# A change to a kernel

A Trainium2 kernel in raw Bass. Each change is traced through the code before it is run; then its result is given, and at the end why.

## The inputs

From the reference program:

~~~python
D_MODEL = 1024
BATCH = 1
SEQ = 1024
DEPTH = 1
HEAD_DIM = 64
N_SWA_HEADS = 8
N_SWA_KV = 2
WINDOW = 128
BLOCK = 128
N_DSA_HEADS = 4
N_IDX_HEADS = 4
IDX_DIM = 64
TOPK_MAX = 256
N_MEM_HEADS = 4
MEM_LEN = 256
N_BRANCH = 3
D_FF = 4 * D_MODEL
ROPE_THETA = 10000.0
EPS = 1e-6
SWA_WIDTH = N_SWA_HEADS * HEAD_DIM
SWA_KV_WIDTH = N_SWA_KV * HEAD_DIM
DSA_WIDTH = N_DSA_HEADS * HEAD_DIM
MEM_WIDTH = N_MEM_HEADS * HEAD_DIM
IN_SPLITS = (SWA_WIDTH, SWA_KV_WIDTH, SWA_KV_WIDTH,
             DSA_WIDTH, HEAD_DIM, HEAD_DIM,
             N_IDX_HEADS * IDX_DIM, IDX_DIM, N_IDX_HEADS,
             MEM_WIDTH, N_BRANCH * D_MODEL)
D_IN = sum(IN_SPLITS)
D_MIX = D_MODEL
D_MLSTM = D_MIX // 2
D_POOL = D_MIX - D_MLSTM
N_MLSTM_HEADS = 4
HEAD_DIM_2 = D_MLSTM // N_MLSTM_HEADS
POOL_WINDOWS = (2, 4, 8, 16)
N_POOL_GROUPS = len(POOL_WINDOWS)
POOL_GROUP_DIM = D_POOL // N_POOL_GROUPS
N_DIRS = 2
N_GATE_COLS = N_DIRS * 2 * N_MLSTM_HEADS
D_FF_2 = 4 * D_MODEL
CHUNK = 128
def setup_inputs(seed=0):
    out = dict(first_inputs(seed))
    for name, value in second_inputs(seed + 1).items():
        if name != "x":
            out[name + "_2"] = value
    return out
def setup_inputs(seed=0):
    import zlib
    import numpy as np
    out = dict(_drawn_inputs(seed))
    spreads = {}
    factors = {'g_mix': 5.251,
     'b_gate': 8.0,
     'sinks': 33.816,
     'g_mem': 8.0,
     'g_mlp': 2.777,
     'b_igate_2': 41.58,
     'g_head_2': 5.01}
    for name, (base, spread) in spreads.items():
        noise = np.random.default_rng([zlib.crc32(name.encode()), seed]).standard_normal(out[name].shape)
        drawn = base * np.exp(spread * noise) if base else spread * noise
        out[name] = __import__('jax').numpy.asarray(drawn.astype(out[name].dtype))
    for name, factor in factors.items():
        out[name] = (out[name] * factor).astype(out[name].dtype)
    return out
~~~

## The kernel

This version passes the check below. Parts that the changes do not touch are left out, as marked.

~~~python
import numpy as np
import concourse.bass as bass
from concourse import mybir
from collections import namedtuple
from contextlib import ExitStack
def build(nc, a, out):
    f32, f32r, i32 = mybir.dt.float32, mybir.dt.float32r, mybir.dt.int32
    ALU = mybir.AluOpType
    ACT = mybir.ActivationFunctionType
    AX = mybir.AxisListType
    ds = bass.ds
    P = 128
    S, D = 1024, 1024
# ... lines 14 to 33 left out
    mod_d = nc.dram_tensor("mod_scratch", (48, P), f32).ap()
# ... lines 35 to 39 left out
    with ctx:
        BASE = (nc.sbuf_base + 31) // 32 * 32
        def at(name, shape, dt, offset):
            return nc.alloc_sbuf_tensor_at(name, shape, dt, offset=BASE + offset)
# ... lines 44 to 50 left out
        SLOT = 32768
        s0, s1, s2, s3 = [SLOT0 + i * SLOT for i in range(4)]
# ... lines 53 to 66 left out
        cols = misc("cols", [P, P])
# ... lines 68 to 78 left out
        modc = misc("modc", [P, 48])
        cact = misc("cact", [P, 8])
# ... lines 81 to 87 left out
        one = misc("one", [P, 1])
        amod = misc("amod", [P, 16])
# ... lines 90 to 95 left out
        c_gmix, c_gmem, c_bgate, c_gmlp, c_gmix2, c_gffn2, c_ghead, c_pool, c_c = \
            0, 8, 16, 40, 48, 56, 64, 68, 72
        c_ada = 80
        NV = 128
        hT = [act_pair("hT0", s0), act_pair("hT1", s1)]
        xin = at("xin", [P, NT, D], f32, s2)
        q_sT = at("q_sT", [P, 4, S], f32, s2)
        k_sT = at("k_sT", [P, 2, S], f32, s2 + 16384)
        q_mT = at("q_mT", [P, 2, 4, 512], f32, 2 * CH)[:, :, :, 256:512].rearrange("p c k q -> p (c k) q")
        q_iT = [at(f"q_iT{h}", [P, S], f32r, s2 + 4096 * h if h < 3 else s3 + 10240) for h in range(4)]
        k_iT = [at("k_iT_hi", [P, S], f32r, mcur[0] - 4096), at("k_iT_lo", [P, S], f32r, s3)]
        q_dT = at("q_dT", [P, 2, S], f32, s2 + 24576)
        v_s = at("v_s", [P, NT, P], f32, s3)
        k_dT = at("k_dT", [P, S], f32, s3 + 4096)
# ... lines 110 to 143 left out
            (s3, s3 + 2048, s3 + 14336, s3 + 16384, mcur[0] - 4096, mcur[0] - 2048))]
        oT = [act_pair("oT0", s0), act_pair("oT1", s1)]
# ... lines 146 to 151 stand in the diff
        lpart = at("local_part", [P, 8, 512], f32, s3)
        xs = at("xs", [P, NT, D], f32, s0)
        xn = at("xn", [P, NT, D], f32, s1)
        junk1 = at("junk1", [P, D], f32, s1 + 28672)
# ... lines 156 to 162 left out
        hq = {p: (at(f"hq{p}_hi", [P, 4, HALF], f32r, o), at(f"hq{p}_lo", [P, 4, HALF], f32r, o + 8192))
              for p, o in ((1, s2), (2, s2 + 16384), (3, s3), (6, s3 + 16384), (5, s1), (7, s1 + 16384), (4, s0))}
        ft = [at(f"hfull{i}", [P, 4, HALF], f32, 8192 * i) for i in range(4)]
        stg = [at("hidden0", [P, 8, HALF], f32, 8192), at("hidden1", [P, 8, HALF], f32, s0 + 16384)]
# ... lines 167 to 170 left out
        RING = (s3 + 16384, s1, s1 + 16384)
# ... lines 172 to 176 left out
        qhT = at("qhT", [P, 4, S], f32, s0)
        khT = at("khT", [P, 4, S], f32, s0 + 16384)
        vx = at("vx", [P, NT, 4, P + 1], f32, s1)
        PADDED = S + 16
        up = at("up", [P, PADDED], f32, s1 + 16544)
        tp = [at("pool_a", [P, PADDED], f32, s1 + 20704), at("pool_b", [P, PADDED], f32, s1 + 24864)]
        yb = [(at(f"yb{i}_hi", [P, 512], f32r, s1 + 20704 + 4160 * i),
               at(f"yb{i}_lo", [P, 512], f32r, s1 + 22752 + 4160 * i)) for i in range(2)]
        wp = at("wp", [P, 4, P], f32, s1 + 29536)
        rg, rbb, rcm, rrev0, rtmp0 = [at("row_" + n, [8, S], f32, s0 + 4096 * i)
                                      for i, n in enumerate(("g", "b", "cm", "cm_rev0", "tmp0"))]
        ogst = [at(f"ogate_stage{i}", [P, 512], f32, s0 + 20480 + 2048 * i) for i in range(2)]
        hjunk = at("head_junk", [P, P], f32, mcur[0] - 4096 + 3072)
        grow = at("gate_rows", [16, S], f32, s0 + 28672)
        gsel = at("gate_sel", [16, 4, 8], f32, mcur[0] - 4096 + 2848)
        sel8a = at("sel8a", [8, 8, P], f32, s0 + 24576)
        eb = [at(f"row_spread{i}", [P, 512], f32, s2 + 24576 + 2048 * i) for i in range(4)]
        hsum = [at("hsum0", [P, 4, 512], f32, s2 + 8192), at("hsum1", [P, 4, 512], f32, s3 + 8192)]
        Cx = at("Cx", [P, 2, 4, P + 1], f32, s1 + 16544)
        vw = at("vw", [P, 2, 4, P + 1], f32, s1 + 20704)
        Nx = at("Nx", [P, 2, 4, P + 1], f32, s1 + 24864)
# ... lines 198 to 205 left out
        sg = at("sg", [P, 2, 512], f32, s1 + 16544)
        yv = at("yv", [P, 2, 512], f32, s1 + 20640)
        yT = [act_pair("yT0", s2), act_pair("yT1", s3)]
        bank = [ctx.enter_context(nc.psum_tensor(f"bank{i}", [P, 512], f32)) for i in range(8)]
        XB = bank[4:]
# ... lines 211 to 215 left out
        vec_in, mem_in, mask_made, ident_made, ifr_made = [sem(n) for n in
            ("vec_in", "mem_in", "mask_made", "ident_made", "ifr_made")]
        x_in = [sem(f"x_in{i}") for i in range(4)]
        n_ss, n_v, n_sq, n_xn, n_tr, n_hi, n_lo = [sem("norm_" + n) for n in
            ("sums", "inv", "sqrt", "xn", "tr", "hi", "lo")]
        pos_f, cols_tr, cols_ok = sem("pos_f"), sem("cols_tr"), sem("cols_ok")
        tab_r, tab_s = sem("tab_r"), sem("tab_s")
        r_ab, r_q, r_tr, r_ev, qm_mm, qm_ev = [sem(n) for n in ("rope_ab", "rope_q", "rope_tr", "rope_ev", "qm_mm", "qm_ev")]
        at_sc, at_s, at_mx, at_ex, at_p, at_tr, at_pt, at_pv, at_oh, at_ol = [sem("at_" + n) for n in
            ("sc", "s", "mx", "ex", "p", "tr", "pt", "pv", "oh", "ol")]
# ... lines 226 to 231 left out
        d_sc, d_s, d_mx, d_ex, d_p, d_tr, d_pt, d_pv, d_oh, d_ol = [sem("dsa_" + n) for n in
            ("sc", "s", "mx", "ex", "p", "tr", "pt", "pv", "oh", "ol")]
        sel_done, sel_neg = sem("sel_done"), sem("sel_neg")
        g_one = sem("held_gate")
        ada_in, ada_s, ada_mm, ada_e, ada_ok = [sem("ada_in0"), sem("ada_in1")], sem("ada_sum"), sem("ada_mm"), sem("ada_e"), sem("ada_ok")
        o_in = sem("o_in")
        row_in, x_gain, x_kept = sem("row_in"), sem("x_gain"), sem("x_kept")
        n_mod, n_mod2 = sem("norm_mod"), sem("norm_mod_odd")
        so_out = [sem("so_out0"), sem("so_out1")]
        wp_in, p_in, p_mix, p_mm, p_hi, p_lo, p_out = [sem("pool_" + n) for n in
            ("w", "in", "mix", "mm", "hi", "lo", "out")]
        gb_in, c_made, vx_one, l_g2, l_rev, l_tr, l_rows, l_e, l_l, l_mp, l_colt, l_colj, l_col, l_ec, l_ce = [
            sem("lstm_" + n) for n in ("gb", "const", "one", "g2", "rev", "tr", "rows", "e", "l", "mp", "colt", "colj",
# ... lines 245 to 250 left out
        y_sq, y_v, y_rt, y_n, y_tr, y_v2, y_hi, y_lo = [sem("y_" + n) for n in
            ("sq", "v", "rt", "n", "tr", "v2", "hi", "lo")]
        yb_in, x2_in = [[sem(f"{n}{i}") for i in range(2)] for n in ("yb_in", "x2_in")]
        y_sg = [sem("y_sg0"), sem("y_sg1")]
        gt_x, mod_out = sem("gt_x"), sem("mod_out")
# ... lines 256 to 260 left out
        Late = namedtuple("Late", "sem base")
        u_in, ho_c, ho_s = [Late(xs_in[0], 80), Late(xs_in[1], 48)], [Late(s, 384) for s in g_out], [Late(s, 64) for s in st_in]
# ... lines 263 to 268 stand in the diff
        a_hi, a_lo, b_hi, b_lo, b_s = [Late(s, 32) for s in (tk_cand, tk_sign, d_s, d_ex, d_p)]
        st_done, bk_done = Late(d_tr, 48), Late(d_pt, 48)
        ev, f_r, f_gt = Late(d_sc, 16), Late(d_pv, 16), Late(gt_x, 16)
        w1 = a["w_in"][0]
        def kpieces(w, col, width):
            return [w[k * P:(k + 1) * P, col:col + width] for k in range(8)]
# ... lines 275 to 298 left out
        C_V, C_G, C_O, C_U, C_K, C_QH, C_OUT2 = 15, 16, 17, 18, 19, 20, 21
# ... lines 300 to 321 left out
        TARGET = {1: (0, 0), 2: (0, 0), 5: (1, 1), 6: (0, 1), 3: (0, 1), 7: (1, 1), 4: (1, 0)}
        SUMMED = {5: 0, 6: 8, 7: 16, 4: 24}
# ... lines 324 to 334 stand in the diff
            return {1: (), 2: (), 5: (), 6: (), 7: (1, 2, 5, 6, 7)}.get(p, (p,))
# ... lines 336 to 361 left out
        FIRST = [kpieces(a["w_mem_kv"][0], 0, 512), kpieces(w1, 0, 512), kpieces(w1, 512, 512),
                 kpieces(w1, 1476, 256), kpieces(w1, 1024, 452)]
# ... lines 364 to 367 left out
        def _(sp):
            def load_chunk(c, pieces, which=None):
                for p in which or range(len(pieces)):
                    src = pieces[p]
                    if 8 * c + p >= NRAW:
                        sp.wait_ge(w_lo, 8 * c + p - NRAW + 1)
                    sp.dma_start(raw[:, p % NRAW, 0:src.shape[1]], src).then_inc(w_in[p % NRAW], 16)
            sp.dma_start(memx[:, :, :], mem_v).then_inc(mem_in, 16)
            for j in range(4):
# ... lines 377 to 379 left out
                for name, row, n in (("g_mix", c_gmix, 8), ("g_mem", c_gmem, 8), ("b_gate", c_bgate, 24),
                                     ("g_mlp", c_gmlp, 8), ("g_mix_2", c_gmix2, 8), ("g_ffn_2", c_gffn2, 8),
                                     ("g_head_2", c_ghead, 4), ("pool_scale_2", c_pool, 4), ("c_2", c_c, 8),
                                     ("b_ada_2", c_ada, 48)):
# ... lines 384 to 388 left out
            for c, pieces in enumerate(FIRST):
                load_chunk(c, pieces)
# ... lines 391 to 397 left out
            load_chunk(C_PS, wide(a["w_proj_swa"][0], 0))
# ... lines 399 to 424 left out
            def local_gate(j):
                if j >= 4:
                    sp.wait_ge(l_part, j - 3)
                sp.dma_start(late[:, 2 + j % 4, :], gates_d[j * P:(j + 1) * P, HALF:S]).then_inc(lo_in[j % 4], 16)
            def other_gates(j):
                if j >= 3:
                    sp.wait_ge(st_lo, 8 + j - 2)
                elif j:
                    sp.wait_ge(l_part, 4 + 2 * j)
                sp.dma_start(late[:, 2 * (j % 3):2 * (j % 3) + 2, :], gates_d[:, HALF:S]
                             .rearrange("(b k p) q -> p b k q", b=3, p=P)[:, 1:3, j, :]).then_inc(la_in[j % 3], 16)
            out_pieces = [kpieces(a["w_out"][0], 0, 512)[k] for k in OUT_K]
# ... lines 437 to 452 left out
            load_chunk(C_OUT + 1, kpieces(a["w_out"][0], 512, 512))
# ... lines 454 to 462 left out
            def ff_loads(k, raw_after, x0, win, wout):
                units = win.rearrange("(k p) (u f) -> u p k f", p=P, f=256)
                rows = wout.rearrange("(v e g p) n -> v g p e n", e=2, g=2, p=P)
                def ada_load(q):
                    if q >= 2:
                        sp.wait_ge(ada_s, q - 1)
                    n, kk = q // 8, q % 8
                    sp.dma_start(adab[q % 2][:, :], a["w_ada_2"][0][kk * P:(kk + 1) * P, n * 512:(n + 1) * 512])\
                        .then_inc(ada_in[q % 2], 16)
# ... lines 472 to 483 left out
                if k == 0:
                    ada_load(0)
# ... lines 486 to 494 stand in the diff
                        hidden_out(k, u, False)
# ... lines 496 to 508 left out
                def b_load(s):
# ... lines 510 to 524 left out
                    sp.dma_start(o, rows[v, g][:, :, n:n + 512]).then_inc(b_in[s % 4].sem, 16)
                for s in range(NS):
# ... lines 527 to 531 left out
                    if 3 <= s < 11:
                        if s == 3:
                            sp.wait_ge(made.sem, made.base + NP * (k + 1))
                        elif s == 7:
# ... lines 536 to 539 left out
            win2 = a["w_in_2"][0]
            load_chunk(C_V, kpieces(win2, 1024, 512))
            load_chunk(C_G, kpieces(win2, 2048, P))
# ... lines 543 to 552 stand in the diff
            load_chunk(C_K, kpieces(win2, 512, 512))
            load_chunk(C_QH, kpieces(win2, 0, 512))
            load_chunk(C_OUT2, kpieces(a["w_out_2"][0], 0, 512))
# ... lines 556 to 567 left out
            load_chunk(C_OUT2 + 1, kpieces(a["w_out_2"][0], 512, 512), range(NRAW))
# ... lines 569 to 574 left out
            sp.wait_ge(x_kept, 16 * 8)
# ... lines 576 to 588 left out
            load_chunk(C_OUT2 + 1, kpieces(a["w_out_2"][0], 512, 512), range(NRAW, 8))
# ... lines 590 to 596 left out
        def _(pool):
            nc.gpsimd.memset(ident[:, :], 0.0).then_inc(ident_made, 1)
            nc.gpsimd.memset(smask[:, :], 0.0).then_inc(mask_made, 1)
            pool.wait_ge(ident_made, 1)
            nc.gpsimd.affine_select(out=ident[:, :], in_=ident[:, :], compare_op=ALU.not_equal, fill=1.0, base=0,
                                    pattern=[[-1, P]], channel_multiplier=1).then_inc(ident_made, 1)
            pool.wait_ge(mask_made, 1)
            nc.gpsimd.affine_select(out=smask[:, 0:P], in_=smask[:, 0:P], compare_op=ALU.is_gt, fill=-BIG, base=0,
                                    pattern=[[1, P]], channel_multiplier=-1).then_inc(mask_made, 1)
            nc.gpsimd.affine_select(out=smask[:, P:2 * P], in_=smask[:, P:2 * P], compare_op=ALU.is_ge, fill=-BIG,
                                    base=0, pattern=[[-1, P]], channel_multiplier=1).then_inc(mask_made, 1)
# ... lines 608 to 612 left out
            def rotate(r, o, h0, n, m, dup):
                A, B = [v[r % 2][:, :].rearrange("p (h u) -> p h u", u=HD) for v in (ra, rb)]
                for lo, op in ((0, ALU.subtract), (32, ALU.add)):
                    x = A[:, h0:h0 + n, lo:lo + 32]
                    y = B[:, h0:h0 + n, 32 - lo:64 - lo]
# ... lines 618 to 651 left out
            def split_lo(c, par):
                for p in range(8):
                    pool.wait_ge(w_hi, 8 * c + p + 1)
                    nc.gpsimd.tensor_tensor(W[par][1][:, p, :], raw[:, p % NRAW, :], W[par][0][:, p, :].bitcast(f32),
                                            ALU.subtract).then_inc(w_lo, 1)
# ... lines 657 to 670 left out
            def mod_row(k):
                return mod_d.rearrange("(s r) c -> s (r c)", r=8)[k:k + 1, :]
# ... lines 673 to 726 left out
            def ff_b_sums(k):
                for p in (5, 6, 7, 4):
                    for v in range(8):
# ... lines 730 to 733 left out
                        pool.wait_ge(b_in[s % 4].sem, b_in[s % 4].base + 16 * (B_COUNT[52 + s % 4] * k + B_COUNT[s]))
                        if p != 7:
# ... lines 736 to 747 stand in the diff
                with nc.allow_non_contiguous_dma(reason="eight numbers"):
# ... lines 749 to 756 stand in the diff
                nc.gpsimd.affine_select(out=o[:, :, :], in_=o[:, :, :], compare_op=ALU.not_equal, fill=1.0, base=0,
                                        pattern=[[-1, 8], [0, P]], channel_multiplier=1).then_inc(c_made, 1)
            pool.wait_ge(x_gain, 8)
            pool.wait_ge(x_kept, 16 * 8)
            nc.gpsimd.memset(anti[:, :], 0.0).then_inc(c_made, 1)
            pool.wait_ge(c_made, 1)
# ... lines 763 to 768 stand in the diff
                    for d, o in ((yh_d, yb[g % 2][0]), (yl_d, yb[g % 2][1])):
                        pool.dma_start(d[g * P:(g + 1) * P, h * HALF:(h + 1) * HALF], o[:, :].bitcast(f32)).then_inc(p_out, 16)
# ... lines 771 to 790 left out
            pool.wait_ge(mod_out, 32)
# ... lines 792 to 798 left out
        def _(act):
            A_ = nc.scalar.activation
            def split_hi(c, par, used, pieces=range(8)):
                for p in pieces:
# ... lines 803 to 805 left out
                    n = WIDTH.get(c, 512) if isinstance(c, int) else 512
# ... lines 807 to 815 left out
            def norm_hi(n0, groups):
                for n, (dst, gain, w) in enumerate(groups):
                    act.wait_ge(n_tr, n0 + n + 1)
                    A_(dst, XB[(n0 + n) % 4][:, 0:w], ACT.Copy, scale=cols[:, gain:gain + 1]).then_inc(n_hi, 1)
# ... lines 820 to 902 left out
            A_(cact[:, :], cols[:, c_c:c_c + 8], ACT.Exp, scale=-1.0).then_inc(ada_e, 1)
# ... lines 904 to 1028 left out
            def ff_setup(k):
                def full(n):
                    i, kk = n % 8, n % 4
# ... lines 1032 to 1133 left out
            def norm_mod_hi(n0, m0, a0, b0, tiles):
                for n in tiles:
# ... lines 1136 to 1139 left out
                    else:
                        act.wait_ge(n_tr, n0 + n + 1)
                        A_(x, x, ACT.Identity, scale=amod[:, a0 + k:a0 + k + 1], bias=modc[:, b0 + k:b0 + k + 1])\
# ... lines 1143 to 1165 left out
            act.wait_ge(x_kept, 16 * 8)
# ... lines 1167 to 1170 left out
            split_hi(C_O, 1, V_AT[7] + 1)
            gates_out(2)
            gates_out(3)
            split_hi(C_U, 0, GOO)
            for n in range(8):
# ... lines 1176 to 1183 left out
                if n == 3:
                    act.wait_ge(l_rows, 1)
# ... lines 1186 to 1189 left out
            def query_out(n):
                act.wait_ge(group_done, GQ + n + 1)
# ... lines 1192 to 1197 stand in the diff
                    if g:
                        act.wait_ge(p_mix, g)
                    A_(up[:, 8 + 512 * h:520 + 512 * h], bank[h][:, :], ACT.Copy).then_inc(group_free, 1)
# ... lines 1201 to 1214 left out
                for h in range(2):
# ... lines 1216 to 1223 left out
                    A_(x, x, ACT.Copy, scale=cols[:, c_pool + g:c_pool + g + 1]).then_inc(p_hi, 1)
# ... lines 1225 to 1278 left out
            first_unit_hi(1, GO2 + 8)
            for h in range(2):
# ... lines 1281 to 1287 stand in the diff
        def _(dve):
            tt, tsc, stt = nc.vector.tensor_tensor, nc.vector.tensor_scalar, nc.vector.scalar_tensor_tensor
            count = [0]
            def link(ins):
                count[0] += 1
                ins.then_inc(chain, 1)
                dve.wait_ge(chain, count[0])
            def split_lo(c, par, pieces=range(8)):
                for p in pieces:
                    n = WIDTH.get(c, 512) if isinstance(c, int) else 512
                    dve.wait_ge(w_hi, 8 * c + p + 1)
                    k = OUT_K[p] if c == C_OUT else p
                    tt(W[par][1][:, k, 0:n], raw[:, p % NRAW, 0:n], W[par][0][:, k, 0:n].bitcast(f32),
                       ALU.subtract).then_inc(w_lo, 1)
            def norm_rstd(lo, hi, k):
                v, r, s = rst[:, 2, lo:hi], rst[:, 1, lo:hi], rst[:, 0, lo:hi]
                link(tsc(v, ss[:, lo:hi], 1.0 / D, EPS, ALU.mult, ALU.add))
# ... lines 1305 to 1310 left out
            def norm_lo(n0, groups):
                for n, (hi, lo, gain, w) in enumerate(groups):
                    dve.wait_ge(n_hi, n0 + n + 1)
                    stt(lo, XB[(n0 + n) % 4][:, 0:w], cols[:, gain:gain + 1], hi.bitcast(f32), ALU.mult,
                        ALU.subtract).then_inc(n_lo, 1)
            dve.wait_ge(vec_in, 16 * 12)
            nc.vector.tensor_copy(posf[:, :], posi[:, :]).then_inc(pos_f, 1)
# ... lines 1318 to 1320 left out
            dve.wait_ge(cols_tr, 1)
            nc.vector.tensor_copy(cols[:, 0:NV], XB[0][:, 0:NV])
# ... lines 1323 to 1325 left out
            for j in range(2):
                tsc(memx[:, j, :], memx[:, j, :], rst[:, 0, 8 + j:9 + j], None, ALU.mult).then_inc(n_xn, 1)
            dve.wait_ge(n_ss, 10)
            norm_rstd(0, 8, 1)
            for j in range(8):
                tsc(xin[:, j, :], xin[:, j, :], rst[:, 0, j:j + 1], None, ALU.mult).then_inc(n_xn, 1)
            split_lo(C_MEM, 0)
            norm_lo(0, [(memT[0][:, k, :], memT[1][:, k, :], c_gmem + k, MEM) for k in range(8)])
            norm_lo(8, [(hT[h][0][:, k, :], hT[h][1][:, k, :], c_gmix + k, 512) for h in range(2) for k in range(8)])
            split_lo(C_Q, 1)
# ... lines 1336 to 1341 left out
            for part in (TWO_PI_A, TWO_PI_B, TWO_PI_C):
                link(stt(ang[:, :, :], red[:, :, :], -part, ang[:, :, :], ALU.mult, ALU.add))
# ... lines 1344 to 1511 left out
            def select(b):
# ... lines 1513 to 1517 left out
                stt(s_, s_, t_, rel[:, 0:n], ALU.is_le, ALU.subtract).then_inc(sel_done, 1)
# ... lines 1519 to 1600 left out
            for j in range(8):
# ... lines 1602 to 1607 left out
                if j >= 4:
                    split_lo(C_OUT, 1, (j - 4,))
            for j in range(8):
# ... lines 1611 to 1620 left out
                if j < 4:
                    split_lo(C_OUT, 1, (4 + j,))
# ... lines 1623 to 1628 left out
            def half_rows(h):
                for t in range(4 * h, 4 * h + 4):
                    tsc(xn[:, t, :], xs[:, t, :], rst[:, 0, t:t + 1], None, ALU.mult).then_inc(n_xn, 1)
# ... lines 1632 to 1638 left out
            for c in range(2):
                if c == 0:
                    split_lo(C_OUT + 1, 0)
                else:
                    first_unit_lo(0)
                for t in range(NT):
                    if c == 0 and t == 0:
                        dve.wait_ge(xs_in[0], 16 * 5)
                    elif c == 0 and t == 5:
# ... lines 1648 to 1660 left out
            def hidden_added(k, u, i):
# ... lines 1662 to 1665 left out
                if u >= 2:
                    dve.wait_ge(h_s.sem, h_s.base + 64 * k + 4 * u - 4)
# ... lines 1668 to 1673 stand in the diff
                dve.wait_ge(ada_in[r % 2], 16 * (r // 2 + 1))
                if kk == 0:
                    if n:
                        dve.wait_ge(ada_mm, n)
                    l = tsc(adac[:, :], x, cact[:, 0:1], None, ALU.mult)
                else:
                    l = stt(adac[:, :], x, cact[:, kk:kk + 1], adac[:, :], ALU.mult, ALU.add)
                l.then_inc(ada_s, 1)
                dve.wait_ge(ada_s, r + 1)
# ... lines 1683 to 1732 left out
            def ff(k, beside):
                ff_setup(k)
                for m, (p, u) in enumerate(SEQ):
                    if p == 2 and u:
                        hidden_added(k, u, T_A11)
                    elif p == 7:
                        hidden_added(k, u, T_A22)
                    elif p == 3:
                        hidden_added(k, u, T_A21)
                    if u + 1 < NU:
# ... lines 1743 to 1759 stand in the diff
                        if s in (9, 25):
                            dve.wait_ge(xr_in.sem, xr_in.base + 128 * k + (64 if s == 9 else 128))
# ... lines 1762 to 1772 left out
            def norm_first_half(s):
# ... lines 1774 to 1780 left out
                for t in {52: (0, 1), 53: (2, 3)}.get(s, ()):
                    tsc(xq[:, t, :], xs[:, t, :], rst[:, 0, t:t + 1], None, ALU.mult).then_inc(n_xn, 1)
# ... lines 1783 to 1788 left out
            def gained(t, g0, gain):
                stt(xs[:, t, :], xs[:, t, :], rst[:, 0, t:t + 1], gain[:, :], ALU.mult, ALU.mult).then_inc(x_gain, 1)
                dve.wait_ge(x_gain, g0 + t + 1)
            def norm_mod_lo(n0, tiles):
                for n in tiles:
                    h, k = n // 8, n % 8
                    if n % 2 == 0:
                        x = XB[(n0 + n + 1) % 4][:, :]
                        dve.wait_ge(n_tr, n0 + n + 2)
                        tsc(x, x, amod[:, k + 1:k + 2], modc[:, k + 1:k + 2], ALU.mult, ALU.add).then_inc(n_mod2, 1)
                    dve.wait_ge(n_hi, n0 + n + 1)
                    tt(h2[h][1][:, k, :], XB[(n0 + n) % 4][:, :], h2[h][0][:, k, :].bitcast(f32), ALU.subtract)\
                        .then_inc(n_lo, 1)
            ff(0, norm_first_half)
            split_lo(C_V, 1, range(4))
            norm_mod_lo(24, range(4))
            split_lo(C_V, 1, range(4, 8))
            norm_mod_lo(24, range(4, 8))
            split_lo(C_G, 0)
# ... lines 1808 to 1814 left out
            link(nc.vector.memset(gsel[:, :, :], 0.0))
            for i in range(2):
# ... lines 1817 to 1824 stand in the diff
            for h in range(2):
                hsl = slice(512 * h, 512 * h + 512)
                tsc(rg[:, hsl], XB[h][0:8, :], gbias[:, 0:1], None, ALU.add)
# ... lines 1828 to 1833 stand in the diff
                x = rbb[:, s_ * P:(s_ + 1) * P]
                l = nc.vector.tensor_tensor_scan(x, x, zero[0:8, 0:1].broadcast_to([8, P]), 0.0, ALU.add, ALU.add)
# ... lines 1836 to 1838 left out
            for s_ in range(8):
                x, e = rg[:, s_ * P:(s_ + 1) * P], (s_ + 1) * P
                link(nc.vector.tensor_tensor_scan(rcm[:, s_ * P:e], x, x, mpc[:, s_:s_ + 1], ALU.max, ALU.max))
                link(nc.vector.tensor_copy(mpc[:, 9 + s_:10 + s_], rcm[:, e - 1:e]))
# ... lines 1843 to 1848 stand in the diff
            dve.wait_ge(l_colj, 1)
            link(nc.vector.tensor_copy(qc[:, :, :, 4:8], XB[3][:, 192:288].rearrange("p (i s r) -> p i s r", i=3, r=4)))
# ... lines 1851 to 1858 left out
            for g in range(4):
# ... lines 1860 to 1863 left out
                if g == 3:
                    split_lo(C_QH, 0)
                src = up
# ... lines 1867 to 1873 left out
                for t in range(win // 2):
                    x = src[:, 8 + t:9 + t]
                    link(tsc(x, x, win / (win // 2 + t), None, ALU.mult))
                    if t:
                        x = src[:, 8 + S - t:9 + S - t]
                        link(tsc(x, x, win / (win // 2 + t), None, ALU.mult))
                stt(tp[(g + 1) % 2][:, 8:8 + S], src[:, 8:8 + S], 1.0 / win, up[:, 8:8 + S], ALU.mult, ALU.subtract)\
# ... lines 1881 to 1885 left out
            split_lo(C_OUT2, 1)
# ... lines 1887 to 1902 left out
            for m, (s_, d) in enumerate(MU):
# ... lines 1904 to 1906 left out
                if m < 14:
# ... lines 1908 to 1911 left out
                    for h in range(4):
                        l = stt(Cx[:, d, h, :], Cx[:, d, h, :], ec[:, 3, s_, 4 * d + h:4 * d + h + 1],
# ... lines 1914 to 1985 left out
            dve.sem_inc(ada_ok, 1)
# ... lines 1987 to 1990 left out
        def _(pe):
            mm = nc.tensor.matmul
# ... lines 1993 to 2001 left out
            def group(g, b, width, pairs, rows=P, c=None):
                if not (isinstance(g, int) and g < 4):
                    pe.wait_ge(group_free, g - 3)
                product(bank[b][0:rows, 0:width], pairs, c).then_inc(group_done, 1)
            def chunk_ready(c):
                pe.wait_ge(w_lo, 8 * (c + 1))
            def transposes(n0, groups, first):
                for n, tiles in enumerate(groups):
                    if n0 + n >= 4:
                        pe.wait_ge(n_lo, n0 + n - 3)
# ... lines 2012 to 2016 left out
            pe.wait_ge(ident_made, 2)
            pe.wait_ge(pos_f, 1)
            nc.tensor.transpose(XB[0][:, 0:NV], vrow[0:NV, :], ident[0:NV, 0:NV])
            nc.tensor.transpose(XB[0][:, P:P + NT], posf[:, :], ident[0:NT, 0:NT]).then_inc(cols_tr, 1)
# ... lines 2021 to 2026 left out
            pe.wait_ge(n_lo, 8)
# ... lines 2028 to 2130 left out
            pe.wait_ge(n_lo, 24)
# ... lines 2132 to 2213 left out
            def dsa_out(v):
# ... lines 2215 to 2218 left out
                for j in range(b + 1):
                    for e in range(2):
                        i = SLOT_OF[2 * v + e, j // 4]
                        l = mm(bank[2][64 * e:64 * e + 64, p * P:(p + 1) * P], v_d[:, j, :],
# ... lines 2223 to 2273 left out
            def second_half_transposes(k0):
                transposes(32 + k0, [[xn[:, 4 + j, k * P:(k + 1) * P] for j in range(4)] for k in range(k0, k0 + 4)],
                           lambda n: (n_xn, 26) if n == 0 else None)
            def first_half_transposes(k0):
                transposes(24 + k0, [[xq[:, j, k * P:(k + 1) * P] for j in range(4)] for k in range(k0, k0 + 4)],
                           lambda n: (n_xn, 22) if n == 0 else None)
            def modulation(n):
                pe.wait_ge(ada_s, 8 * n + 8)
# ... lines 2282 to 2287 stand in the diff
                        pe.wait_ge(n_xn, x0 + n // 2 + 4)
                    if n >= 4:
# ... lines 2290 to 2297 left out
                for m, (p, u) in enumerate(SEQ):
# ... lines 2299 to 2303 left out
                    elif p in (6, 7, 4):
                        pe.wait_ge(sn[{6: 0, 7: 1, 4: 2}[p]].sem, sn[{6: 0, 7: 1, 4: 2}[p]].base + 16 * k + u + 1)
                    elif p == 3:
                        pe.wait_ge(c_add.sem, c_add.base + 48 * k + 3 * u + 2)
                    elif p in (2, 5) and u:
                        pe.wait_ge(c_add.sem, c_add.base + 48 * k + 3 * u - (2 if p == 2 else 0))
                    o = bank[{2: 2, 5: 3, 3: 3}.get(p, u % 2)][:, :]
                    fresh = p in (1, 2, 5)
                    (lh, ll), (rh, rl) = wq[p], hq[p]
                    for q in range(4):
                        mm(o, lh[:, q, :], rh[:, q, :], start=(fresh and q == 0), stop=False, skip_group_check=True)
# ... lines 2315 to 2322 stand in the diff
                    pe.wait_ge(b_lo.sem, b_lo.base + NS * k + s + 1)
                    if s == 8 and k == 0:
                        pe.wait_ge(ada_ok, 1)
                    fresh = p in (1, 2, 5)
                    for e in range(2):
                        for j in range(4):
# ... lines 2329 to 2340 left out
                            mm(o, ra_hi[r][:, e, js], rb_hi[r][:, e, :], start=(fresh and v == 0 and e == 0), stop=False, skip_group_check=True)
                            mm(o, ra_hi[r][:, e, js], rb_lo[r][:, e, :], start=False, stop=False, skip_group_check=True)
                            l = mm(o, ra_lo[r][:, e, js], rb_hi[r][:, e, :], start=False, stop=end, skip_group_check=True)
# ... lines 2344 to 2347 left out
            pe.wait_ge(n_lo, 32)
# ... lines 2349 to 2378 left out
            pe.wait_ge(n_lo, 40)
            for t in range(4, 8):
# ... lines 2381 to 2390 stand in the diff
                            bwd = grow[:, S - 1 - 512 * h:(S - 513 - 512 * h) if h == 0 else None:-1]
# ... lines 2392 to 2397 stand in the diff
                    for i, row in enumerate((rg, rbb, rcm)):
# ... lines 2399 to 2401 left out
                    for r in range(8):
                        l = mm(XB[2][:, 17 * r:17 * r + 17], sel8a[:, r, :], mpc[:, :], start=True, stop=True)
                    l.then_inc(l_colt, 1)
            transposed(C_O, GOO, behind_o)
            def pool_products(g):
                pe.wait_ge(p_mix, g + 1)
                for h in range(2):
# ... lines 2409 to 2411 left out
                    mm(XB[n % 2][:, :], wp[:, g, :], tp[(g + 1) % 2][:, 8 + 512 * h:520 + 512 * h], start=True, stop=True)\
                        .then_inc(p_mm, 1)
            for g in range(4):
                for par, c in ((0, C_U), (1, C_K)):
# ... lines 2416 to 2422 left out
                    if g == 0 and par == 0:
                        pe.wait_ge(l_col, 1)
                        mm(XB[3][:, 192:288], anti[:, :], qc[:, :, :, 4:8], start=True, stop=True).then_inc(l_colj, 1)
# ... lines 2426 to 2442 left out
            def scores(m):
# ... lines 2444 to 2447 left out
                for h in range(4):
                    l = mm(bank[m % 2][:, h * P:(h + 1) * P], khT[:, h, c * P:(c + 1) * P], qhT[:, h, c * P:(c + 1) * P],
# ... lines 2450 to 2512 left out
~~~

## The check

Each version is built for the chip and then run in the instruction-level simulator with its race detector on. The run must end, and the outputs must be finite and agree with the reference within bounds. A version can fail by a data race, a semaphore race, a deadlock, NaN or inf, wrong values, a read of memory that it has not written, or a refusal by the build. The simulator fills memory that was never written with NaN and refuses most reads of bytes that still belong to an earlier tile.

## Change 1, to the kernel above

~~~diff
--- before.py
+++ after.py
@@ -146,6 +146,8 @@
         ROW0 = mcur[0] - 4096
         adab = [at(f"ada{i}", [P, 512], f32, ROW0 + 2048 * i) for i in range(2)]
         adac = at("ada_sum", [P, 512], f32, 30720)
+        late_w = [at(f"ada_late{i}", [P, 512], f32, (s0 if i < 3 else s1 + 16544) + 2048 * (i % 3)) for i in range(6)]
+        late_sum = [at(f"ada_late_sum{i}", [P, 512], f32, s1 + 22688 + 2048 * i) for i in range(3)]
         mT = [act_pair("mT0", s2), act_pair("mT1", s3)]
         stage = [at(f"stage{i}", [P, 3, 512], f32, t3 + 6144 * i) for i in range(2)]
         late = at("stage_late", [P, 6, 512], f32, s0 + 20480)
@@ -263,6 +265,8 @@
         a_in = [Late(la_in[0], 48), Late(la_in[1], 48), Late(la_in[2], 32), Late(o_in, 128)]
         b_in = [Late(s, 48) for s in x_in]
         xr_out, xr_in = Late(vec_in, 192), Late(mem_in, 16)
+        late_in = [Late(ada_in[0], 448), Late(ada_in[1], 448), Late(ident_made, 2), Late(mask_made, 3), Late(cols_tr, 1),
+                   Late(pos_f, 1)]
         w_s, wq_hi, wq_lo, made, c_add, c_rl, c_sq = [Late(s, 24) for s in (at_sc, at_s, at_mx, at_ex, at_pv, at_oh, at_ol)]
         sn = [Late(s, 24) for s in (at_p, at_tr, at_pt)]
         h_s, f_tr, h_f, h_hi, h_lo, ht_d, ht_p = [Late(s, 24) for s in (r_ab, r_q, r_tr, r_ev, is_sc, is_r, is_s)]
@@ -324,11 +328,12 @@
         B_COUNT = {}
         for s, (p, v) in enumerate(STEPS):
             B_COUNT[s] = B_COUNT.get(s - 4, 0) + (0 if p == 3 else 1)
-        ADA_AT = (0, 1, 1, 1, 2, 1, 1, 1)
-        ADA_OPS = {}
-        for m in range(8, 104):
-            n, j = (m - 8) // 8, m % 8
-            ADA_OPS[m] = [8 * n + sum(ADA_AT[:j]) + i for i in range(ADA_AT[j])]
+        ADA_N, ADA_R = 7, 56
+        ADA_AT = (0, 1, 2, 3, 4, 6, 7, 8)
+        ADA_OPS = {8 + 14 * n + j: 8 * n + i for n in range(ADA_N) for i, j in enumerate(ADA_AT)}
+        ADA_MM = {8 + 14 * n + 11: n for n in range(ADA_N)}
+        LATE_BUF = {r: (r - ADA_R) % 6 if r < ADA_R + 24 else 3 + (r - ADA_R) % 3 for r in range(ADA_R, 96)}
+        LATE_NO = {r: sum(LATE_BUF[q] == LATE_BUF[r] for q in range(ADA_R, r + 1)) for r in LATE_BUF}
         def unit_split_at(p, u):
             if u:
                 return (p,)
@@ -486,9 +491,8 @@
                     ada_load(1)
                 for m, (p, u) in enumerate(SEQ):
                     if k == 0:
-                        for r in ADA_OPS.get(m, ()):
-                            if r + 2 < 96:
-                                ada_load(r + 2)
+                        if m in ADA_OPS and ADA_OPS[m] + 2 < ADA_R:
+                            ada_load(ADA_OPS[m] + 2)
                     if p == 7 and u:
                         hidden_out(k, u - 1, True)
                     if p == 3 and u + 1 < NU:
@@ -543,10 +547,24 @@
             for t in range(NT):
                 sp.wait_ge(x_gain, t + 1)
                 sp.dma_start(x1_d[:, t, :], xs[:, t, :]).then_inc(x_kept, 16)
+            def late_loads(lo, hi):
+                for r in range(lo, hi):
+                    b = LATE_BUF[r]
+                    if LATE_NO[r] > 1:
+                        sp.wait_ge(ada_s, max(q for q in range(ADA_R, r) if LATE_BUF[q] == b) + 1)
+                    sp.dma_start(late_w[b][:, :], a["w_ada_2"][0][r % 8 * P:(r % 8 + 1) * P, r // 8 * 512:(r // 8 + 1) * 512])\
+                        .then_inc(late_in[b].sem, 16)
+            sp.wait_ge(n_xn, 26)
+            sp.wait_ge(x_kept, 16 * 8)
+            late_loads(ADA_R, ADA_R + 3)
             sp.wait_ge(n_tr, 40)
+            late_loads(ADA_R + 3, ADA_R + 6)
             sp.dma_start(wp[:, :, :], a["w_pool_2"][0].rearrange("g c e -> c g e")).then_inc(wp_in, 16)
-            load_chunk(C_O, kpieces(win2, 1536, 512))
+            load_chunk(C_O, kpieces(win2, 1536, 512), range(4))
+            late_loads(ADA_R + 6, ADA_R + 24)
+            load_chunk(C_O, kpieces(win2, 1536, 512), range(4, 8))
             load_chunk(C_U, kpieces(win2, 2064, 512))
+            late_loads(ADA_R + 24, 96)
             sp.wait_ge(l_mp, 1)
             for i, o in enumerate((rtmp0, rrev0)):
                 sp.dma_start(rows_d[i], o[:, :]).then_inc(rows_out, 16)
@@ -736,12 +754,8 @@
                             pool.wait_ge(b_lo.sem, b_lo.base + NS * k + STEP[{5: 1, 6: 5, 4: 6}[p], v] + 1)
                         nc.gpsimd.tensor_tensor(o, x, y, ALU.subtract).then_inc(b_s.sem, 1)
             ff_sums(0)
-            pool.wait_ge(ada_s, 96)
+            pool.wait_ge(ada_s, ADA_R)
             row(rowv, a["g_final"].rearrange("(o n) -> o n", o=1))
-            pool.wait_ge(ada_ok, 1)
-            with nc.allow_non_contiguous_dma(reason="two rows of the modulation, from columns"):
-                for k in (16, 40):
-                    pool.dma_start(mod_d[k:k + 8, :].rearrange("k p -> p k"), modc[:, k:k + 8]).then_inc(mod_out, 16)
             ff_b_sums(0)
             pool.wait_ge(n_tr, 40)
             for i, name in enumerate(("b_igate_2", "b_fgate_2")):
@@ -749,8 +763,6 @@
                     pool.dma_start(gbias[:, i:i + 1], a[name][0].rearrange("d h -> (d h)").rearrange("(r o) -> r o", o=1))\
                         .then_inc(gb_in, 16)
             nc.gpsimd.memset(vx[:, :, :, P:P + 1], 1.0)
-            nc.gpsimd.memset(up[:, 0:8], 0.0)
-            nc.gpsimd.memset(up[:, S + 8:S + 16], 0.0).then_inc(vx_one, 1)
             def selector(o, n):
                 nc.gpsimd.memset(o[:, :, :], 0.0).then_inc(c_made, 1)
                 pool.wait_ge(c_made, n + 1)
@@ -763,6 +775,13 @@
             nc.gpsimd.affine_select(out=anti[:, :], in_=anti[:, :], compare_op=ALU.not_equal, fill=1.0, base=-(P - 1),
                                     pattern=[[1, P]], channel_multiplier=1).then_inc(c_made, 1)
             selector(sel8a, 2)
+            pool.wait_ge(ada_s, 96)
+            nc.gpsimd.memset(up[:, 0:8], 0.0)
+            nc.gpsimd.memset(up[:, S + 8:S + 16], 0.0).then_inc(vx_one, 1)
+            pool.wait_ge(ada_ok, 6)
+            with nc.allow_non_contiguous_dma(reason="two rows of the modulation, from columns"):
+                for k in (16, 40):
+                    pool.dma_start(mod_d[k:k + 8, :].rearrange("k p -> p k"), modc[:, k:k + 8]).then_inc(mod_out, 16)
             for g in range(4):
                 for h in range(2):
                     pool.wait_ge(p_lo, 2 * g + h + 1)
@@ -1192,6 +1211,7 @@
                 A_(qhT[:, n // 2, (n % 2) * 512:(n % 2 + 1) * 512], bank[n % 4][:, :], ACT.Copy, scale=qscale)\
                     .then_inc(group_free, 1)
             act.wait_ge(vx_one, 1)
+            act.wait_ge(ada_mm, 12)
             for g in range(4):
                 for h in range(2):
                     act.wait_ge(group_done, GU + 4 * g + h + 1)
@@ -1281,7 +1301,7 @@
                 stats(6 + h, h, junk1, lambda t: (x_add, 16 + 1 + t))
             ff(1)
             stats(9, 1, junk2[1], lambda t: (ev.sem, ev.base + 28 + 21 + t))
-            act.wait_ge(ada_ok, 2)
+            act.wait_ge(ada_ok, 7)
             for t in range(4, 8):
                 A_(xs[:, t, :], xs[:, t, :], ACT.Copy, scale=rst[:, 0, t:t + 1]).then_inc(n_mod, 1)
         @block.vector
@@ -1668,6 +1688,29 @@
                     if i != T_A21:
                         dve.wait_ge(ho_c[(u + 1) % 2].sem, ho_c[(u + 1) % 2].base + 16 * (8 * k + u // 2))
                 tt(x, bank[b][:, :], snap_of(u, j), ALU.add).then_inc(c_add.sem, 1)
+            def scale_columns(i, g, sc):
+                x = amod[:, 8 * i:8 * i + 8]
+                link(tsc(x, modc[:, sc:sc + 8], 1.0, None, ALU.add))
+                link(tt(x, x, cols[:, g:g + 8], ALU.mult))
+            def late_modulation(n):
+                o = late_sum[(n - ADA_N) % 3][:, :]
+                if n >= ADA_N + 3:
+                    dve.wait_ge(ada_mm, n - 2)
+                for kk in range(8):
+                    r = 8 * n + kk
+                    x = late_w[LATE_BUF[r]][:, :]
+                    dve.wait_ge(late_in[LATE_BUF[r]].sem, late_in[LATE_BUF[r]].base + 16 * LATE_NO[r])
+                    if kk == 0:
+                        l = tsc(o, x, cact[:, 0:1], None, ALU.mult)
+                    else:
+                        l = stt(o, x, cact[:, kk:kk + 1], o, ALU.mult, ALU.add)
+                    l.then_inc(ada_s, 1)
+                    dve.wait_ge(ada_s, r + 1)
+            def late_columns(n):
+                dve.wait_ge(ada_mm, max(n + 1, ADA_N + 3))
+                tt(modc[:, 4 * n:4 * n + 4], XB[1][:, 4 * n:4 * n + 4], cols[:, c_ada + 4 * n:c_ada + 4 * n + 4], ALU.add)\
+                    .then_inc(ada_ok, 1)
+                dve.wait_ge(ada_ok, n - 5)
             def modulation(r):
                 n, kk = r // 8, r % 8
                 x = adab[r % 2][:, :]
@@ -1743,17 +1786,15 @@
                         for p_ in unit_split_at(p, u):
                             unit_lo(k, p_, u + 1)
                     if k == 0:
-                        for r in ADA_OPS.get(m, ()):
-                            modulation(r)
+                        if m in ADA_OPS:
+                            modulation(ADA_OPS[m])
                     if u == NU - 1 and p in (7, 4):
                         step_lo(k, 0 if p == 7 else 1)
                 if k == 0:
-                    dve.wait_ge(ada_mm, 12)
-                    tt(modc[:, :], bank[4][:, 0:48], cols[:, c_ada:c_ada + 48], ALU.add).then_inc(ada_ok, 1)
+                    dve.wait_ge(ada_mm, ADA_N)
+                    tt(modc[:, 0:28], bank[4][:, 0:28], cols[:, c_ada:c_ada + 28], ALU.add).then_inc(ada_ok, 1)
                     dve.wait_ge(ada_ok, 1)
-                    for i, (g, sc) in enumerate(((c_gmix2, 8), (c_gffn2, 32))):
-                        link(tsc(amod[:, 8 * i:8 * i + 8], modc[:, sc:sc + 8], 1.0, None, ALU.add))
-                        link(tt(amod[:, 8 * i:8 * i + 8], amod[:, 8 * i:8 * i + 8], cols[:, g:g + 8], ALU.mult))
+                    scale_columns(0, c_gmix2, 8)
                 for s in range(2, NS):
                     step_lo(k, s)
                     if s >= 8 and s % 8 == 1:
@@ -1817,8 +1858,14 @@
                 for d in range(2):
                     l = nc.vector.tensor_copy(gsel[:, 2 * i + d, 4 * d:4 * d + 4], ident[0:16, 8 * d + 4 * i:8 * d + 4 * i + 4])
             l.then_inc(l_g2, 1)
-            for c in (C_O, C_U):
-                split_lo(c, c % 2)
+            for n in range(ADA_N, ADA_N + 3):
+                late_modulation(n)
+            split_lo(C_O, 1)
+            for n in range(ADA_N, ADA_N + 3):
+                late_columns(n)
+            scale_columns(1, c_gffn2, 32)
+            split_lo(C_U, 0)
+            late_modulation(10)
             dve.wait_ge(l_tr, 1)
             dve.wait_ge(gb_in, 32)
             dve.wait_ge(x_kept, 16 * 8)
@@ -1828,6 +1875,8 @@
                 l = tsc(rbb[:, hsl], XB[2 + h][0:8, :], gbias[:, 1:2], None, ALU.add)
             link(l)
             stt(rtmp0[:, :], rbb[:, :], -1.0, rbb[:, :], ALU.mult, ALU.min).then_inc(l_rows, 1)
+            late_modulation(11)
+            late_columns(10)
             dve.wait_ge(l_l, 1)
             link(stt(rbb[:, :], rbb[:, :], 0.0, rtmp0[:, :], ALU.min, ALU.subtract))
             for s_ in range(8):
@@ -1843,6 +1892,7 @@
                 link(tt(mpc[:, s_ + 1:s_ + 2], rcm[:, e - 1:e], rbb[:, e - 1:e], ALU.add))
             tsc(rtmp0[:, :], rcm[:, :], -1.0, None, ALU.mult)
             tsc(rrev0[:, ::-1], rcm[:, :], -1.0, None, ALU.mult).then_inc(l_mp, 1)
+            late_columns(11)
             dve.wait_ge(l_colt, 1)
             nc.vector.tensor_copy(qc[:, :, :, :], XB[3][:, 0:192].rearrange("p (i s r) -> p i s r", i=3, r=8)).then_inc(l_col, 1)
             split_lo(C_K, 1)
@@ -2282,6 +2332,12 @@
                 for e in range(4):
                     l = mm(bank[4][:, 4 * n + e:4 * n + e + 1], adac[:, e * P:(e + 1) * P], one[:, :], start=True, stop=True)
                 l.then_inc(ada_mm, 1)
+            def late_modulation(n):
+                pe.wait_ge(ada_s, 8 * n + 8)
+                for e in range(4):
+                    l = mm(XB[1][:, 4 * n + e:4 * n + e + 1], late_sum[(n - ADA_N) % 3][:, e * P:(e + 1) * P], one[:, :],
+                           start=True, stop=True)
+                l.then_inc(ada_mm, 1)
             def ff(k, x0, g1):
                 for n in range(16):
                     if n % 8 == 0:
@@ -2315,8 +2371,8 @@
                         mm(o, lh[:, q, :], rl[:, q, :], start=False, stop=False, skip_group_check=True)
                         l = mm(o, ll[:, q, :], rh[:, q, :], start=False, stop=(q == 3), skip_group_check=True)
                     l.then_inc(made.sem, 1)
-                    if k == 0 and m % 8 == 1 and m >= 17:
-                        modulation((m - 17) // 8)
+                    if k == 0 and m in ADA_MM:
+                        modulation(ADA_MM[m])
                 for s, (p, v) in enumerate(STEPS):
                     oi, r = s // 8, s % 3
                     pe.wait_ge(a_lo.sem, a_lo.base + NS * k + s + 1)
@@ -2381,10 +2437,14 @@
                 values(t)
             gates(2)
             gates(3)
+            pe.wait_ge(n_lo, 40)
+            for n in range(ADA_N, ADA_N + 3):
+                late_modulation(n)
             def behind_o(n):
                 if n == 0:
                     pe.wait_ge(group_free, GOO)
                     pe.wait_ge(l_g2, 1)
+                    pe.wait_ge(ada_ok, 4)
                     for i in range(2):
                         for h in range(2):
                             fwd = grow[:, 512 * h:512 * h + 512]
@@ -2392,6 +2452,10 @@
                             mm(XB[2 * i + h][0:8, :], gsel[:, 2 * i, :], fwd, start=True, stop=False)
                             l = mm(XB[2 * i + h][0:8, :], gsel[:, 2 * i + 1, :], bwd, start=False, stop=True)
                     l.then_inc(l_tr, 1)
+                elif n in (4, 6):
+                    pe.wait_ge(l_rows, 1)
+                    pe.wait_ge(ada_ok, 4 if n == 4 else 5)
+                    late_modulation(10 if n == 4 else 11)
                 elif n == 7:
                     pe.wait_ge(c_made, 4)
                     pe.wait_ge(l_mp, 1)
~~~

### Trace

1. The diff, in its order:
   - New SBUF: `late_w[0..2]` at s0..s0+6144, `late_w[3..5]` at s1+16544..s1+22688, `late_sum[0..2]` at s1+22688..s1+28832.
   - `late_in`: bases on `ada_in[0/1]` (448), `ident_made` (2), `mask_made` (3), `cols_tr` (1), `pos_f` (1).
   - Schedule tables: 7 groups (56 rows) early in ff(0), rows 56..95 late.
   - SP: fewer `ada_load`s; `late_loads` around C_O and C_U.
   - Pool: `ada_s` wait 96→56; `up` memsets and `mod_d` DMAs moved later behind `ada_s` 96 and `ada_ok` 6.
   - ACT: adds `ada_mm` 12 before `up`; `ada_ok` 2→7.
   - DVE: late sums, late columns, `amod` half 1 moved.
   - PE: `late_modulation` into XB[1], columns 28..47; waits on `ada_ok` in `behind_o`.

2. Early part. Ops sit at m = 8+14n+{0,1,2,3,4,6,7,8}; n=0 gives m 8..16, n=3 gives 50..58, n=6 gives 92..100. PE multiplies at m=19, 61, 103. The old code multiplied up to m=105 (`(m-17)//8`=11), so `SEQ` reaches 103. DVE's first op of n+1 is at m=22+14n and waits `ada_mm` ≥ n+1, given by PE at m=19+14n; this is looser than the old distance of zero. PE's `ada_s` wait is met by DVE at m=16+14n. SP loads rows 0,1, then r+2 up to 55: 28 per semaphore, 28·16=448. That equals the late base.

3. Do the other bases hold? `ident_made` receives memset 1 and affine_select 1: 2. `mask_made` receives 1+1+1: 3. `cols_tr` and `pos_f` receive 1 each in the printed lines. Their early waiters, such as `pe.wait_ge(ident_made, 2)`, pass long before the first layer's results exist, and the late DMAs follow `n_xn` 26 and `x_kept` 128. Each late buffer has one DMA in flight: the reload waits for `ada_s` of its previous row. The Trainium skill (DMA page) says only the full 16 means landed, and overlapping DMAs on one semaphore break this; here they do not overlap.

4. Buffer numbers. r=56..61 use bufs 0..5; r=62 is buf 0, waits `ada_s` 57; r=79 is buf 5, waits 74. r=80 is buf 3+(24%3)=3, previous row 77, waits 78, LATE_NO 5. r=95 is buf 3+(39%3)=3, previous 92, waits 93. DVE waits base+16·LATE_NO in each case. Correct.

5. Do loads into s0 damage `xs`? SP first waits `n_xn` 26 and all eight `x1_d` copies (`x_kept` 128), so the scaled rows and saved rows are done. Later, `rg` and the first half of `rbb` reuse these bytes, written by DVE after late_modulation(9); the last rows in bufs 0..2 are 74, 75, 76, all consumed. No overlap in time.

6. Does s1+16544 up to s1+28832 still hold `xn` tiles 4..7? Bufs 3..5 load after SP's `n_tr` 40. `late_sum[0]` is written once row 56 lands, whose load precedes that wait. DVE however has already issued its `n_lo` work: PE's `n_lo` 40 precedes `l_tr`, and between `l_g2` and the `l_tr` wait the old code had only splits, so the norm work lies before. The last `n_lo` follows `n_hi`, which follows `n_tr` 40. Closed. `vx` ends at s1+16512 and `wp` begins at s1+29536, both clear.

7. Reuse by `up` and `tp`: `up` covers late_w 3,4; Pool's memsets follow `ada_s` 96, and ACT writes only after `vx_one` and `ada_mm` 12. `tp[0]` and `tp[1]` overlap the sums; DVE has itself waited `ada_mm` 12 in late_columns(11). The selectors keep their c_made order (1,2,3,4), and they now precede the `ada_s` 96 wait, so PE's `c_made` 4 is not blocked by it.

8. Sum buffers: n=10 uses sum 0, last used by n=7, waits `ada_mm` 8; n=11 uses sum 1, last used by n=8, waits 9. Both exact.

9. XB[1] (bank 5). PE writes 28..39 after `n_lo` 40. DVE reads after `ada_mm` 10, by the `max`, so no read falls among these writes. Gate products overwrite XB[1] only after `ada_ok` 4. The next write, `behind_o(4)`, waits `l_rows`, signalled after DVE read all four banks, and `ada_ok` 4. DVE reads columns 40..43 after `ada_mm` 11; `behind_o(6)` waits `ada_ok` 5. Columns 44..47 are read after `ada_mm` 12; the next printed XB[1] write is a pool product behind `p_mix`, later on DVE. Single start=True products accumulate nothing, so the bit clearing described on the Trainium skill's PSUM page loses no partial sum.

10. `ada_ok`: ff(0) gives 1; columns 7..11 give 2,3,4,5,6, matching `n - 5`; final `sem_inc` gives 7. Pool's 6 and ACT's 7 agree. `amod[8:16]` needs modc 32..39, which are n=8,9, done by then. The first half uses 0..15 out of 0..27. The second gate row 40..47 is n=10,11, behind `ada_ok` 6.

11. Is there a cycle? DVE late 7..9 need loads up to row 79, which need `ada_s` and C_O pieces 0..3 besides SP's earlier waits for `n_xn` 26, `x_kept` 128 and `n_tr` 40. Those pieces' `w_lo` waits fall within completed C_G when NRAW is at least 4; its value is left out. C_O pieces 4..7 then follow; `split_lo(C_O)` does not wait for the late products. PE reaches the late products after gates(3), whose drains ACT issues after its C_O split, itself independent of late columns. DVE columns 7..9 then pass, C_U splits, SP finishes C_U and loads rows 80..87, DVE sums 10 and waits `l_tr` from `behind_o(0)`, needing `ada_ok` 4: given.

12. After `l_rows`, ACT at n=3 proceeds; DVE sums 11, needing loads 88..95, which wait only on `ada_s`. `ada_mm` 11 comes from `behind_o(4)`, which needs only `l_rows`; then `ada_ok` 5 releases `behind_o(6)`. `behind_o(7)` waits `l_mp`, which precedes late_columns(11) on DVE and needs no `ada_mm` 12. ACT's `ada_mm` 12 stands after the C_O drains that PE needs. No cycle.

13. `rowv` waits `ada_s` 56: all `adab` reads are finished then, since later rows use `late_w`. `mod_out` increments remain 32 and Pool waits for 32 later; whether an earlier left-out line reads `mod_d` is not visible.

14. The riskiest access is the shared XB[1] between late columns and gate rows, closed by `ada_ok` 4, `l_rows` and `ada_ok` 5. The remaining doubt lies in left-out lines such as NRAW. The forecast is a pass.

Verdict before the run: it passes the check (chance of passing: 83 in 100).

### Result

The version passed the check.

## Why change 1 passed

A near version failed with a data race:

~~~text
PsumBankConflict: PSUM bank conflict (core 0): DVE READ(bank5) and the earlier PE WRITE(bank5) both use PSUM bank 5, partitions 0-31, and nothing orders them: the earlier instruction is PE instruction #6846 and engine DVE is only synchronized with PE instructions through #6838.
Prior Instruction I-21206 :  PE Matmult out=[dt.float32@bank5_set+39:[[512, 128], [1, 1]]] in=[dt.float32@one_76_set:[[1, 128], [1, 1]], dt.float32@ada_late_sum2_170_set+384:[[512, 128], [1, 128]]] start_tensor_calc=True stop_tensor_calc=True tile_size=(128, 128) tile_position=(0, 0)  update:S[ada_mm]++1
[cut]
~~~

From that version to this one:

~~~diff
--- before.py
+++ after.py
@@ -1708,5 +1708,5 @@
                     dve.wait_ge(ada_s, r + 1)
             def late_columns(n):
-                dve.wait_ge(ada_mm, n + 1)
+                dve.wait_ge(ada_mm, max(n + 1, ADA_N + 3))
                 tt(modc[:, 4 * n:4 * n + 4], XB[1][:, 4 * n:4 * n + 4], cols[:, c_ada + 4 * n:c_ada + 4 * n + 4], ALU.add)\
                     .then_inc(ada_ok, 1)
@@ -2455,4 +2455,5 @@
                 elif n in (4, 6):
                     pe.wait_ge(l_rows, 1)
+                    pe.wait_ge(ada_ok, 4 if n == 4 else 5)
                     late_modulation(10 if n == 4 else 11)
                 elif n == 7:
~~~

The easiest place to break is bank 5, `XB[1]`, where PE writes one modulation group while DVE reads another group's columns. Different columns do not help: the Trainium skill's PSUM page makes two engines in one bank and quadrant at once a collision, and the checker orders accesses by bank and partitions.

The near version had `dve.wait_ge(ada_mm, n + 1)`. Its message names a PE write to column 39 from `ada_late_sum2` at +384: group 9, e=3. DVE was ordered only through #6838. With four matmuls per group and consecutive numbering, #6846 ends group 9 and #6838 ends group 7, so the reader is likely `late_columns(7)`, released at `ada_mm` 8.

Now `max(n + 1, ADA_N + 3)` makes groups 7, 8 and 9 all wait for `ada_mm` 10, after the last of the twelve matmuls.

The other added line guards the later writes. `ada_ok` 5 means `late_columns(10)` has read columns 40..43 before PE writes 44..47. That pair without its wait was not run alone. `ada_ok` 4 at n=4 repeats the wait in `behind_o(0)`.

On a chip. No chip run of this version is shown, and a pass in the simulator leaves that open.

The trace in hindsight. The forecast was right. Step 9 decided it: it names the `max` and `ada_ok` 5.

Step 7 is false at "`up` covers late_w 3,4": `up` is 4160 bytes and ends at s1+20704, so it also covers the first 64 bytes of `late_w[5]`, which starts at s1+20640. The same `ada_s` 96 wait protects them.

Step 12 is false at "which needs only `l_rows`": `behind_o(4)` also waits `ada_ok` 4 and `ada_s` 88. Both are given before DVE needs `ada_mm` 11, so no cycle follows.

Steps 6, 9, 11 and 13 leaned on left-out lines: the remaining norm splits, other writes of `XB[1]`, NRAW, and readers of `mod_d`. The pass settles them for the simulator.

To carry over. When small products and their column reads are moved into a PSUM bank shared by PE and DVE, check that each DVE read waits for every PE write already free to issue into that bank, and that PE's next write waits for that read, even when the columns differ.
